# A change to a kernel

A Trainium2 kernel in Tile. Each change is traced through the code before it is run; then its result is given, and at the end why.

## The inputs

From the reference program:

~~~python
D_MODEL = 2048
BATCH = 1
SEQ = 512
DEPTH = 1
NORM_EPS = 1e-6
N_BRANCH = 4
BRANCH_WIDTH = D_MODEL // 2
NUM_BUCKETS = 32
MAX_DISTANCE = 128
A_QK_DIM = 64
A_V_DIM = 2 * A_QK_DIM
A_HEADS = BRANCH_WIDTH // A_V_DIM
A_WIDTH = A_HEADS * A_V_DIM
Q_BLOCK = 128
B_HEAD_DIM = 64
B_HEADS = BRANCH_WIDTH // B_HEAD_DIM
B_KV_HEADS = B_HEADS // 4
B_WIDTH = B_HEADS * B_HEAD_DIM
WINDOW = 128
C_HEAD_DIM = 64
C_HEADS = BRANCH_WIDTH // C_HEAD_DIM
C_WIDTH = C_HEADS * C_HEAD_DIM
C_GROUPS = 2
C_STATE = 128
C_CONV = 4
CHUNK = 128
C_CONV_CH = C_WIDTH + 2 * C_GROUPS * C_STATE
D_WIDTH = BRANCH_WIDTH
D_CONV = 31
IN_SPLITS = (
    2 * A_HEADS * A_QK_DIM, 2 * A_HEADS * A_QK_DIM, A_WIDTH, A_WIDTH,
    B_WIDTH, B_KV_HEADS * B_HEAD_DIM, B_KV_HEADS * B_HEAD_DIM, B_WIDTH,
    C_CONV_CH, C_HEADS, C_WIDTH,
    2 * D_WIDTH, D_WIDTH,
    N_BRANCH * D_MODEL,
)
N_IN = sum(IN_SPLITS)
kernel_name = "hybrid_diffattn_swa_ssd_conformer"
_first_inputs = setup_inputs
~~~

The reference program's inputs, by name, type and shape:

~~~text
x: float32 [1, 512, 2048]
norm_w: float32 [1, 2048]
w_in: float32 [1, 2048, 20496]
diff_lambda: float32 [1, 4, 64]
diff_subln_w: float32 [1, 128]
swa_sinks: float32 [1, 16]
ssd_conv_w: float32 [1, 4, 1536]
ssd_conv_b: float32 [1, 1536]
ssd_dt_bias: float32 [1, 16]
ssd_a_log: float32 [1, 16]
ssd_d: float32 [1, 16]
ssd_norm_w: float32 [1, 1024]
conf_conv_w: float32 [1, 31, 1024]
conf_conv_b: float32 [1, 1024]
conf_ln_w: float32 [1, 1024]
conf_ln_b: float32 [1, 1024]
w_branch: float32 [1, 4, 1024, 2048]
w_out: float32 [1, 2048, 2048]
rel_bias: float32 [32, 24]
final_norm_w: float32 [2048]
~~~

## The kernel

This version passes the check below.

~~~python
import math
from contextlib import ExitStack
import numpy as np
import concourse.bass as bass
import concourse.tile as tile
from concourse import mybir
from concourse._compat import with_exitstack
from concourse.masks import make_identity, make_upper_triangular
F32 = mybir.dt.float32
F32R = mybir.dt.float32r
BF16 = mybir.dt.bfloat16
AF = mybir.ActivationFunctionType
ALU = mybir.AluOpType
AX = mybir.AxisListType
PSUM = bass.MemoryType.PSUM
DRAM = bass.MemoryType.DRAM
P = 128
S = 512
D = 2048
NT = S // P
KT = D // P
BW = 1024
NB = BW // P
EPS = 1e-6
BIG = -1e30
LAM_INIT = 0.8 - 0.6 * math.exp(-0.3 * 0)
AQ, AK, AV, AG = 0, 1024, 2048, 3072
BQ, BK, BV, BG = 4096, 5120, 5376, 5632
CX, CB, CC = 6656, 7680, 7936
CDT, CZ = 8192, 8208
DV, DGT, DG = 9232, 10256, 11280
MG = 12304
GLA = 4
DLAG = 2
PLA = 6
def build_sequence():
    seq = []
    def proj(col):
        for half in range(2):
            seq.append(("p", col, half))
    def gates(br):
        def gate(c):
            proj(MG + br * D + c * P)
        for c in range(GLA):
            gate(c)
        for c in range(KT):
            seq.append(("u", br, c))
            if c + GLA < KT:
                gate(c + GLA)
    for g in range(2):
        proj(CB + g * P)
        proj(CC + g * P)
        for j in range(4):
            proj(CX + (g * 4 + j) * P)
        for j in range(4):
            proj(CZ + (g * 4 + j) * P)
    gates(2)
    for c in range(NB + DLAG):
        if c < NB:
            proj(DV + c * P)
            proj(DGT + c * P)
        if c >= DLAG:
            proj(DG + (c - DLAG) * P)
    gates(3)
    for h in range(8):
        proj(AQ + h * P)
        proj(AK + h * P)
        proj(AV + h * P)
        proj(AG + h * P)
    gates(0)
    for j in range(2):
        proj(BK + j * P)
        proj(BV + j * P)
    for j in range(8):
        proj(BQ + j * P)
        proj(BG + j * P)
    gates(1)
    for eb in range(3):
        for k2 in range(KT // 2):
            seq.append(("o", eb * S, k2 * 2, 2, S))
    for eh in range(2):
        for k4 in range(KT // 4):
            seq.append(("o", 3 * S + eh * 256, k4 * 4, 4, 256))
    return seq
@with_exitstack
def hybrid_trunk(ctx, tc, x, norm_w, w_in, diff_lambda, diff_subln_w, swa_sinks, ssd_conv_w,
                 ssd_conv_b, ssd_dt_bias, ssd_a_log, ssd_d, ssd_norm_w, conf_conv_w, conf_conv_b,
                 conf_ln_w, conf_ln_b, w_branch, w_out, rel_bias, final_norm_w, onehot, ext, out,
                 dbg=None):
    nc = tc.nc
    V, A, G, T = nc.vector, nc.scalar, nc.gpsimd, nc.tensor
    const = ctx.enter_context(tc.tile_pool(name="const", bufs=1))
    hp = ctx.enter_context(tc.tile_pool(name="hp", bufs=4))
    mp = ctx.enter_context(tc.tile_pool(name="mp", bufs=4))
    yp = ctx.enter_context(tc.tile_pool(name="yp", bufs=NB))
    wp = ctx.enter_context(tc.tile_pool(name="wp", bufs=3))
    tp = ctx.enter_context(tc.tile_pool(name="tp", bufs=12))
    sp = ctx.enter_context(tc.tile_pool(name="sp", bufs=4))
    ps = ctx.enter_context(tc.tile_pool(name="ps", bufs=1, space=PSUM))
    dram = ctx.enter_context(tc.tile_pool(name="dram", bufs=1, space=DRAM))
    def acc_tile():
        return ps.tile([P, S], F32, tag="acc", bufs=3, name="acc")
    def tr_tile():
        return ps.tile([P, S], F32, tag="tr", bufs=2, name="tr")
    def s_tile(m):
        return ps.tile([P, S], F32, tag=f"s{m}", name=f"s{m}")
    def o_tile():
        return ps.tile([P, S], F32, tag="o", name="o")
    def tmp(n=S):
        return tp.tile([P, 544], F32, tag="t", name="t")[:, :n]
    def keep(tag):
        return yp.tile([P, S], F32, tag=tag, name="keep_" + tag)
    def split(src, hi, lo):
        A.copy(hi, src)
        V.tensor_tensor(lo, src, hi.bitcast(F32), op=ALU.subtract)
    xt = []
    for t in range(NT):
        xx = mp.tile([P, D], F32, tag="m", name="xt")
        nc.sync.dma_start(xx, x[0, t * P:(t + 1) * P, :])
        xt.append(xx)
    nw4 = keep("yh")
    nc.scalar.dma_start(nw4[:4], bass.AP(norm_w.tensor, norm_w.offset, [[S, 4], [1, S]]))
    ident = const.tile([P, P], F32, name="ident")
    make_identity(nc, ident)
    mhalf = const.tile([P, 8], F32, name="mhalf")
    G.memset(mhalf, -0.5)
    tri = const.tile([P, P], F32, name="tri")
    anti = const.tile([P, P], F32, name="anti")
    ones = const.tile([P, P], F32, name="ones")
    rows = const.tile([P, 3, P], F32, name="rows")
    def pow_rstd(dst, src, n, scale):
        u = sp.tile([P, 8], F32, tag="pw", name="pw")
        V.tensor_scalar(u[:, :n], src, scale, EPS, op0=ALU.mult, op1=ALU.add)
        G.tensor_tensor(dst, u[:, :n], mhalf[:, :n], op=ALU.pow)
    nwb = []
    for r in range(4):
        pt = tr_tile() if r % 2 == 0 else s_tile(r // 2)
        T.matmul(pt, lhsT=ident[:4, r:r + 1].to_broadcast([4, P]), rhs=nw4[:4, :], start=True, stop=True)
        w = keep("yh")
        A.copy(w, pt)
        nwb.append(w)
    hhq = [hp.tile([P, 4, S], F32R, tag="hh", name="hh") for _ in range(4)]
    hlq = [hp.tile([P, 4, S], F32R, tag="hl", name="hl") for _ in range(4)]
    hh = [hhq[k // 4][:, k % 4, :] for k in range(KT)]
    hl = [hlq[k // 4][:, k % 4, :] for k in range(KT)]
    ssq = const.tile([P, NT, 2], F32, name="ssq")
    sst = const.tile([P, NT], F32, name="sst")
    rst = const.tile([P, NT], F32, name="rst")
    banks = [acc_tile, acc_tile, acc_tile, lambda: s_tile(0), lambda: s_tile(1), tr_tile, tr_tile, o_tile]
    for t in range(NT):
        for c in range(2):
            junk = tp.tile([P, 1088], BF16, tag="t", name="junk")[:, :2 * S]
            A.activation(junk, xt[t][:, c * 2 * S:(c + 1) * 2 * S], AF.Square, accum_out=ssq[:, t, c:c + 1])
        V.tensor_tensor(sst[:, t:t + 1], ssq[:, t, 0:1], ssq[:, t, 1:2], op=ALU.add)
        pow_rstd(rst[:, t:t + 1], sst[:, t:t + 1], 1, 1.0 / D)
        dg = tmp(P)
        V.tensor_scalar(dg, ident, rst[:, t:t + 1], None, op0=ALU.mult)
        for c in range(4):
            xw = keep("yl")
            (G if c == 3 else V).tensor_tensor(xw, xt[t][:, c * S:(c + 1) * S], nwb[c], op=ALU.mult)
            pt = banks[(t * 4 + c) % 8]()
            for b in range(4):
                T.matmul(pt[:, b * P:(b + 1) * P], lhsT=xw[:, b * P:(b + 1) * P], rhs=dg, start=True, stop=True)
            ptv = pt.rearrange("p (k r) -> p k r", k=4)
            hi = hhq[c][:, :, t * P:(t + 1) * P]
            A.copy(hi, ptv)
            V.tensor_tensor(hlq[c][:, :, t * P:(t + 1) * P], ptv, hi.bitcast(F32), op=ALU.subtract)
    make_upper_triangular(nc, tri, 1.0, True)
    G.memset(anti, 0.0)
    G.affine_select(anti, anti, [[1, P]], ALU.not_equal, 1.0, base=-(P - 1), channel_multiplier=1)
    G.memset(ones, 1.0)
    def bcast_row(ap, n, name, src=None):
        t = const.tile([P, n], F32, name=name)
        G.dma_start(t, bass.AP(ap.tensor, ap.offset, [[0, P], [1, n]]))
        return t
    VR = [("cb", ssd_conv_b, 12), ("fb", conf_conv_b, 8), ("lw", conf_ln_w, 8),
          ("lb", conf_ln_b, 8), ("sn", ssd_norm_w, 8), ("sl", diff_subln_w, 1), ("cw", ssd_conv_w, 48)]
    base, off = 0, {}
    for nm, ap, n in VR:
        G.dma_start(rows[base:base + n, 0, :], bass.AP(ap.tensor, ap.offset, [[P, n], [1, P]]))
        off[nm] = base
        base += n
    NV = base
    for a in range(2):
        G.dma_start(rows[:124, 1 + a, :],
                    bass.AP(conf_conv_w.tensor, conf_conv_w.offset + a * 124 * P, [[P, 124], [1, P]]))
    cols = const.tile([P, NV + 248], F32, name="cols")
    pt = tr_tile()
    T.transpose(pt[:, :NV], rows[:NV, 0, :], ident[:NV, :NV])
    for a in range(2):
        T.transpose(pt[:, (a + 1) * P:(a + 1) * P + 124], rows[:124, 1 + a, :], ident[:124, :124])
    V.tensor_copy(cols[:, :NV], pt[:, :NV])
    for a in range(2):
        V.tensor_copy(cols[:, NV + a * 124:NV + (a + 1) * 124], pt[:, (a + 1) * P:(a + 1) * P + 124])
    def col(nm, i):
        return cols[:, off[nm] + i:off[nm] + i + 1]
    seq = build_sequence()
    w_in_v = w_in[0].rearrange("(k p) n -> p k n", p=P)
    w_br_v = w_branch[0].rearrange("b (k p) n -> b p k n", p=P)
    w_out_v = w_out[0].rearrange("(k p) n -> p k n", p=P)
    pieces = {}
    last_w = []
    state = {"made": 0, "used": 0}
    def make_piece(i):
        key = seq[i]
        late = False
        if key[0] == "p":
            _, a, b = key
            src, sh = w_in_v[:, b * 8:(b + 1) * 8, a:a + P], [P, 8, P]
        elif key[0] == "u":
            _, a, b = key
            src, sh = w_br_v[a, :, :, b * P:(b + 1) * P], [P, 8, P]
        else:
            _, e0, k0, nk, ne = key
            src, sh = w_out_v[:, k0:k0 + nk, e0:e0 + ne], [P, nk, ne]
            late = e0 == 3 * S + 256
        raw = wp.tile(sh, F32, tag="wr", name="wr")
        nc.sync.dma_start(raw, src)
        if late:
            if not last_w:
                for _ in range(4):
                    last_w.append(mp.tile([P, 2, 4, 256], F32R, tag="m", name="last_w"))
            hi, lo = last_w[key[2] // 4][:, 0], last_w[key[2] // 4][:, 1]
        else:
            hi = wp.tile(sh, F32R, tag="wh", name="wh")
            lo = wp.tile(sh, F32R, tag="wl", name="wl")
        A.copy(hi, raw)
        V.tensor_tensor(lo, raw, hi.bitcast(F32), op=ALU.subtract)
        pieces[i] = (hi, lo)
    def next_piece(key):
        i = state["used"]
        assert seq[i] == key, (seq[i], key)
        state["used"] += 1
        while state["made"] < min(len(seq), i + PLA + 1):
            make_piece(state["made"])
            state["made"] += 1
        return pieces.pop(i)
    def gemm(acc, keys, xs):
        n = 0
        last = len(keys) * 8 - 1
        for key in keys:
            wh, wl = next_piece(key)
            for k in range(8):
                xh, xl = xs[n]
                T.matmul(acc, lhsT=wh[:, k, :], rhs=xh, start=(n == 0), stop=False)
                T.matmul(acc, lhsT=wh[:, k, :], rhs=xl, start=False, stop=False)
                T.matmul(acc, lhsT=wl[:, k, :], rhs=xh, start=False, stop=(n == last))
                n += 1
    hx = list(zip(hh, hl))
    def proj(c):
        acc = acc_tile()
        gemm(acc, [("p", c, 0), ("p", c, 1)], hx)
        return acc
    def silu_of(acc, dst):
        sg = tmp()
        A.activation(sg, acc, AF.Sigmoid)
        V.tensor_tensor(dst, acc, sg, op=ALU.mult)
    merged = [None] * KT
    def gates(br, ys, first):
        sgs = {}
        def gate(c):
            acc = proj(MG + br * D + c * P)
            sg = tmp()
            A.activation(sg, acc, AF.Sigmoid)
            sgs[c] = sg
        for c in range(GLA):
            gate(c)
        for c in range(KT):
            acc = acc_tile()
            gemm(acc, [("u", br, c)], ys)
            if first:
                if c % 4 == 0:
                    merged[c // 4] = mp.tile([P, 4, S], F32, tag="m", name="merged")
                V.tensor_tensor(merged[c // 4][:, c % 4, :], acc, sgs.pop(c), op=ALU.mult)
            else:
                u = tmp()
                V.tensor_tensor(u, acc, sgs.pop(c), op=ALU.mult)
                m = merged[c // 4][:, c % 4, :]
                G.tensor_tensor(m, m, u, op=ALU.add)
            if c + GLA < KT:
                gate(c + GLA)
    def y_pair():
        return (yp.tile([P, S], F32R, tag="yh", name="yh"), yp.tile([P, S], F32R, tag="yl", name="yl"))
    def dump(nm, ys):
        if dbg is not None and nm in dbg:
            for c, (hi, lo) in enumerate(ys):
                t = tmp()
                V.tensor_tensor(t, hi.bitcast(F32), lo.bitcast(F32), op=ALU.add)
                nc.sync.dma_start(dbg[nm][c * P:(c + 1) * P, :], t)
    def row_of_tokens(cols4):
        pt = tr_tile()
        for t in range(NT):
            T.matmul(pt[:, t * P:(t + 1) * P], lhsT=cols4[:, t:t + 1].to_broadcast([P, P]), rhs=ident,
                     start=True, stop=True)
        return pt
    alog = bcast_row(ssd_a_log, 16, "alog")
    dtb = bcast_row(ssd_dt_bias, 16, "dtb")
    drow = bcast_row(ssd_d, 16, "drow")
    neg_a = const.tile([P, 16], F32, name="neg_a")
    dcol = const.tile([P, 8], F32, name="dcol")
    dt = const.tile([P, 4, 16], F32, name="dt")
    acum = const.tile([P, 64], F32, name="acum")
    cdec = const.tile([P, 4, 16], F32, name="cdec")
    sdec = const.tile([P, 4, 16], F32, name="sdec")
    acum_d = dram.tile([64, P], F32, name="acum_d")
    def load_dt():
        raw = tmp(KT * 16).rearrange("p (k c) -> p k c", k=KT)
        G.dma_start(raw, w_in_v[:, :, CDT:CDT + 16])
        w = mp.tile([P, KT, P], F32R, tag="m", name="dtw")
        A.copy(w[:, :, 0:16], raw)
        V.tensor_tensor(w[:, :, 16:32], raw, w[:, :, 0:16].bitcast(F32), op=ALU.subtract)
        A.copy(w[:, :, 32:P].rearrange("p k (c n) -> p k c n", n=16), raw.unsqueeze(2).to_broadcast([P, KT, 6, 16]))
        return w
    def do_dt(w):
        acc = acc_tile()
        for k in range(KT):
            T.matmul(acc, lhsT=w[:, k, :], rhs=hh[k], start=(k == 0), stop=False)
            T.matmul(acc, lhsT=w[:, k, :], rhs=hl[k], start=False, stop=(k == KT - 1))
        draw = tmp()
        V.tensor_copy(draw[:32], acc[:32])
        pt = tr_tile()
        for t in range(NT):
            T.transpose(pt[:, t * 32:(t + 1) * 32], draw[:32, t * P:(t + 1) * P], ident[:32, :32])
        ptv = pt[:, :P].rearrange("p (t c) -> p t c", t=NT)
        lo = tmp(64).rearrange("p (t c) -> p t c", t=NT)
        V.tensor_copy(lo, ptv[:, :, 16:32])
        v = tmp(64).rearrange("p (t c) -> p t c", t=NT)
        V.tensor_tensor(v, ptv[:, :, 0:16], lo, op=ALU.add)
        V.tensor_tensor(v, v, dtb.unsqueeze(1).to_broadcast([P, NT, 16]), op=ALU.add)
        nabs = tmp(64).rearrange("p (t c) -> p t c", t=NT)
        V.tensor_scalar(nabs, v, -1.0, None, op0=ALU.mult)
        V.tensor_tensor(nabs, nabs, v, op=ALU.min)
        u = tmp(64).rearrange("p (t c) -> p t c", t=NT)
        A.activation(u, nabs, AF.Exp)
        den = tmp(64).rearrange("p (t c) -> p t c", t=NT)
        V.tensor_scalar(den, u, 2.0, None, op0=ALU.add)
        V.reciprocal(den, den)
        s1 = u
        V.tensor_tensor(s1, u, den, op=ALU.mult)
        s2 = den
        V.tensor_tensor(s2, s1, s1, op=ALU.mult)
        pl = nabs
        V.tensor_scalar(pl, s2, 2.0 / 17, 2.0 / 15, op0=ALU.mult, op1=ALU.add)
        for n in (13, 11, 9, 7, 5, 3, 1):
            V.tensor_tensor(pl, pl, s2, op=ALU.mult)
            V.tensor_scalar(pl, pl, 2.0 / n, None, op0=ALU.add)
        V.tensor_tensor(pl, pl, s1, op=ALU.mult)
        V.tensor_scalar(v, v, 0.0, None, op0=ALU.max)
        V.tensor_tensor(dt, v, pl, op=ALU.add)
        A.activation(neg_a, alog, AF.Exp)
        V.tensor_scalar(neg_a, neg_a, -1.0, None, op0=ALU.mult)
        da = tmp(64).rearrange("p (t c) -> p t c", t=NT)
        V.tensor_tensor(da, dt, neg_a.unsqueeze(1).to_broadcast([P, NT, 16]), op=ALU.mult)
        daf = da.rearrange("p t c -> p (t c)")
        pt = tr_tile()
        T.matmul(pt[:, 0:64], lhsT=tri, rhs=daf, start=True, stop=True)
        T.matmul(pt[:, 64:128], lhsT=ones, rhs=daf, start=True, stop=True)
        V.tensor_copy(acum, pt[:, 0:64])
        A.activation(cdec.rearrange("p t c -> p (t c)"), pt[:, 64:128], AF.Exp)
        sd = sdec.rearrange("p t c -> p (t c)")
        V.tensor_tensor(sd, pt[:, 64:128], acum, op=ALU.subtract)
        A.activation(sd, sd, AF.Exp)
        pt = tr_tile()
        T.transpose(pt[:64, :P], acum, ident)
        at = tmp(P)
        V.tensor_copy(at[:64], pt[:64, :P])
        G.dma_start(acum_d, at[:64])
        dv = drow.rearrange("p (c h) -> p c h", h=2)
        for hf in range(2):
            V.tensor_copy(dcol[hf * 64:(hf + 1) * 64, :], dv[hf * 64:(hf + 1) * 64, :, hf])
    def conv4(acc, ch, dst):
        pad = tmp(S + 3)
        G.memset(pad[:, 0:3], 0.0)
        A.copy(pad[:, 3:], acc)
        c = tmp()
        V.tensor_scalar(c, pad[:, 0:S], col("cw", ch), col("cb", ch), op0=ALU.mult, op1=ALU.add)
        for j in range(1, 4):
            V.scalar_tensor_tensor(c, pad[:, j:j + S], col("cw", j * 12 + ch), c, op0=ALU.mult, op1=ALU.add)
        sg = tmp()
        A.activation(sg, c, AF.Sigmoid)
        V.tensor_tensor(dst, c, sg, op=ALU.mult)
    ys_c = []
    dtw = load_dt()
    for g in range(2):
        bT, cT = tmp(), tmp()
        conv4(proj(CB + g * P), 8 + g, bT)
        conv4(proj(CC + g * P), 10 + g, cT)
        xT = []
        for j in range(4):
            xj = keep("yh")
            conv4(proj(CX + (g * 4 + j) * P), g * 4 + j, xj)
            xT.append(xj)
        if g == 0:
            do_dt(dtw)
        dtg = dt[:, :, g * 8:(g + 1) * 8]
        xdt = mp.tile([P, NT, S], F32, tag="m", name="xdt")
        xdec = mp.tile([P, NT, S], F32, tag="m", name="xdec")
        for j in range(4):
            pt = tr_tile()
            for t in range(NT):
                T.transpose(pt[:, t * P:(t + 1) * P], xT[j][:, t * P:(t + 1) * P], ident)
            V.tensor_tensor(xdt[:, :, j * P:(j + 1) * P].rearrange("p t (h d) -> p t h d", h=2),
                            pt.rearrange("p (t h d) -> p t h d", t=NT, h=2),
                            dtg[:, :, 2 * j:2 * j + 2].unsqueeze(3).to_broadcast([P, NT, 2, 64]), op=ALU.mult)
        for t in range(NT - 1):
            G.tensor_tensor(xdec[:, t, :].rearrange("p (h d) -> p h d", h=8),
                            xdt[:, t, :].rearrange("p (h d) -> p h d", h=8),
                            sdec[:, t, g * 8:(g + 1) * 8].unsqueeze(2).to_broadcast([P, 8, 64]), op=ALU.mult)
        btok = tmp(3 * P)
        pt = tr_tile()
        for t in range(NT - 1):
            T.transpose(pt[:, t * P:(t + 1) * P], bT[:, t * P:(t + 1) * P], ident)
        A.copy(btok, pt[:, :3 * P])
        prev = [None] * NT
        for t in range(NT - 1):
            st = s_tile(t % 2)
            T.matmul(st, lhsT=btok[:, t * P:(t + 1) * P], rhs=xdec[:, t, :], start=True, stop=True)
            pv = tmp()
            if t == 0:
                V.tensor_copy(pv, st)
            else:
                V.tensor_tensor(pv.rearrange("p (h d) -> p h d", h=8),
                                prev[t].rearrange("p (h d) -> p h d", h=8),
                                cdec[:, t, g * 8:(g + 1) * 8].unsqueeze(2).to_broadcast([P, 8, 64]), op=ALU.mult)
                V.tensor_tensor(pv, pv, st, op=ALU.add)
            prev[t + 1] = pv
        sz = []
        for j in range(4):
            z = keep("yl")
            silu_of(proj(CZ + (g * 4 + j) * P), z)
            sz.append(z)
        for t in range(NT):
            se = mp.tile([P, 2, 8, P], F32, tag="m", name="se")
            row = se[:, 1]
            G.dma_start(row, bass.AP(acum_d.tensor, acum_d.offset + (t * 16 + g * 8) * P,
                                     [[0, P], [P, 8], [1, P]]))
            for h in range(8):
                i = t * 16 + g * 8 + h
                V.tensor_scalar(se[:, 0, h, :], row[:, h, :], acum[:, i:i + 1], 0.0,
                                op0=ALU.subtract, op1=ALU.min)
            A.activation(se[:, 0], se[:, 0], AF.Exp)
            pc = tr_tile()
            T.matmul(pc[:, :P], lhsT=bT[:, t * P:(t + 1) * P], rhs=cT[:, t * P:(t + 1) * P],
                     start=True, stop=True)
            cbm = tmp(P)
            V.tensor_tensor(cbm, pc[:, :P], tri, op=ALU.mult)
            V.tensor_tensor(se[:, 0], se[:, 0], cbm.unsqueeze(1).to_broadcast([P, 8, P]), op=ALU.mult)
            if t > 0:
                A.activation(row, row, AF.Exp)
                G.tensor_tensor(row, row, cT[:, t * P:(t + 1) * P].unsqueeze(1).to_broadcast([P, 8, P]),
                                op=ALU.mult)
            po = o_tile()
            for h in range(8):
                j, hf = h // 2, h % 2
                o = po[hf * 64:(hf + 1) * 64, j * P:(j + 1) * P]
                T.matmul(o, lhsT=xdt[:, t, h * 64:(h + 1) * 64], rhs=se[:, 0, h, :],
                         start=True, stop=(t == 0))
                if t > 0:
                    T.matmul(o, lhsT=prev[t][:, h * 64:(h + 1) * 64], rhs=row[:, h, :],
                             start=False, stop=True)
            for j in range(4):
                xj = xT[j][:, t * P:(t + 1) * P]
                V.scalar_tensor_tensor(xj, xj, dcol[:, g * 4 + j:g * 4 + j + 1], po[:, j * P:(j + 1) * P],
                                       op0=ALU.mult, op1=ALU.add)
        sqs = tmp()
        for j in range(4):
            V.tensor_tensor(xT[j], xT[j], sz[j], op=ALU.mult)
            if j == 0:
                A.activation(sqs, xT[j], AF.Square)
            else:
                sq = tmp()
                A.activation(sq, xT[j], AF.Square)
                G.tensor_tensor(sqs, sqs, sq, op=ALU.add)
        pt = tr_tile()
        for t in range(NT):
            T.matmul(pt[:, t:t + 1], lhsT=sqs[:, t * P:(t + 1) * P], rhs=ones[:, 0:1], start=True, stop=True)
        rs = sp.tile([P, 8], F32, tag="rs", name="rs")
        pow_rstd(rs[:, :4], pt[:, :4], 4, 1.0 / 512)
        rb = row_of_tokens(rs)
        for j in range(4):
            y = tmp()
            V.scalar_tensor_tensor(y, xT[j], col("sn", g * 4 + j), rb, op0=ALU.mult, op1=ALU.mult)
            yh, yl = y_pair()
            split(y, yh, yl)
            ys_c.append((yh, yl))
    dump("c", ys_c)
    gates(2, ys_c, True)
    cv, sgd = [], []
    csum = const.tile([P, S], F32, name="csum")
    for c in range(NB + DLAG):
        if c < NB:
            vacc = proj(DV + c * P)
            gacc = proj(DGT + c * P)
            pad = tmp(S + 30)
            G.memset(pad[:, 0:30], 0.0)
            sg = tmp()
            A.activation(sg, gacc, AF.Sigmoid)
            V.tensor_tensor(pad[:, 30:], vacc, sg, op=ALU.mult)
            y = keep("yl")
            V.tensor_scalar(y, pad[:, 0:S], cols[:, NV + c:NV + c + 1], col("fb", c), op0=ALU.mult, op1=ALU.add)
            for j in range(1, 31):
                V.scalar_tensor_tensor(y, pad[:, j:j + S], cols[:, NV + j * 8 + c:NV + j * 8 + c + 1], y,
                                       op0=ALU.mult, op1=ALU.add)
            if c == 0:
                G.tensor_copy(csum, y)
            else:
                G.tensor_tensor(csum, csum, y, op=ALU.add)
            cv.append(y)
        if c >= DLAG:
            sg = keep("yh")
            silu_of(proj(DG + (c - DLAG) * P), sg)
            sgd.append(sg)
    pm = s_tile(0)
    T.matmul(pm, lhsT=ones, rhs=csum, start=True, stop=True)
    mean = tmp()
    A.activation(mean, pm, AF.Copy, scale=1.0 / BW)
    for c in range(NB):
        (G if c % 3 == 2 else V).tensor_tensor(cv[c], cv[c], mean, op=ALU.subtract)
        if c == 0:
            A.activation(csum, cv[c], AF.Square)
        else:
            sq = tmp()
            A.activation(sq, cv[c], AF.Square)
            V.tensor_tensor(csum, csum, sq, op=ALU.add)
    pt = tr_tile()
    for t in range(NT):
        T.matmul(pt[:, t:t + 1], lhsT=csum[:, t * P:(t + 1) * P], rhs=ones[:, 0:1], start=True, stop=True)
    rs = sp.tile([P, 8], F32, tag="rs", name="rs")
    pow_rstd(rs[:, :4], pt[:, :4], 4, 1.0 / BW)
    rb = row_of_tokens(rs)
    rbs = const.tile([P, S], F32, name="rbs")
    A.copy(rbs, rb)
    ys_d = []
    for c in range(NB):
        u = tmp()
        V.tensor_tensor(u, cv[c], rbs, op=ALU.mult)
        s2 = tmp()
        A.activation(s2, u, AF.Sigmoid, bias=col("lb", c), scale=col("lw", c))
        A.activation(u, u, AF.Identity, bias=col("lb", c), scale=col("lw", c))
        G.tensor_tensor(s2, s2, sgd[c], op=ALU.mult)
        V.tensor_tensor(u, u, s2, op=ALU.mult)
        yh, yl = y_pair()
        split(u, yh, yl)
        ys_d.append((yh, yl))
    dump("d", ys_d)
    gates(3, ys_d, False)
    rel = const.tile([P, 24], F32, name="rel")
    G.dma_start(rel[:32], rel_bias)
    G.dma_start(rel[32:34], ext)
    vec_d = dram.tile([24, 640], F32, name="vec_d")
    for a in range(2):
        n = 512 if a == 0 else 128
        oh = tmp(n)
        G.dma_start(oh[:34], onehot[:, a * 512:a * 512 + n])
        pt = tr_tile()
        T.matmul(pt[:24, :n], lhsT=rel[:34], rhs=oh[:34], start=True, stop=True)
        vb = tmp(n)
        V.tensor_copy(vb[:24], pt[:24, :n])
        G.dma_start(vec_d[:, a * 512:a * 512 + n], vb[:24])
    def reversed_blocks(ap):
        (ps_, pn), (st, _) = ap.ap
        return bass.AP(ap.tensor, ap.offset + st * (P - 1), [[ps_, pn], [st * P, NT], [-st, P]])
    def scaled_queries(acc):
        q = tmp()
        A.activation(q.rearrange("p (t r) -> p t r", t=NT), reversed_blocks(acc), AF.Copy, scale=0.125)
        return q
    def toeplitz(dst, head, start, n):
        G.dma_start(dst, bass.AP(vec_d.tensor, vec_d.offset + head * 640 + start, [[1, P], [1, n]]))
    dl = const.tile([P, 256], F32, name="dl")
    G.dma_start(dl, bass.AP(diff_lambda.tensor, diff_lambda.offset, [[0, P], [1, 256]]))
    dlv = dl.rearrange("p (m a d) -> p m a d", m=2, a=2)
    lp = const.tile([P, 2, 64], F32, name="lp")
    V.tensor_tensor(lp, dlv[:, :, 0, :], dlv[:, :, 1, :], op=ALU.mult)
    l2 = const.tile([P, 2], F32, name="l2")
    V.tensor_reduce(l2, lp, axis=AX.X, op=ALU.add)
    A.activation(l2, l2, AF.Exp)
    nlam = const.tile([P, 1], F32, name="nlam")
    V.tensor_tensor(nlam, l2[:, 1:2], l2[:, 0:1], op=ALU.subtract)
    V.tensor_scalar(nlam, nlam, -LAM_INIT, None, op0=ALU.add)
    slw = const.tile([P, 1], F32, name="slw")
    V.tensor_scalar(slw, col("sl", 0), 1.0 - LAM_INIT, None, op0=ALU.mult)
    ys_a = []
    for h in range(8):
        tb = tmp()
        toeplitz(tb, h, 0, S)
        kT, vT, vtok = tmp(), tmp(), tmp()
        qT = scaled_queries(proj(AQ + h * P))
        A.copy(kT, proj(AK + h * P))
        A.copy(vT, proj(AV + h * P))
        sg = keep("yl")
        silu_of(proj(AG + h * P), sg)
        pt = tr_tile()
        for t in range(NT):
            T.transpose(pt[:, t * P:(t + 1) * P], vT[:, t * P:(t + 1) * P], ident)
        A.copy(vtok, pt)
        po = o_tile()
        ss = sp.tile([P, 8], F32, tag="ss", name="ss")
        for i in range(NT):
            n = (i + 1) * P
            mx = sp.tile([P, 2], F32, tag="mx", name="mx")
            sm = sp.tile([P, 2], F32, tag="sm", name="sm")
            pr = []
            for m in range(2):
                pm = s_tile(m)
                T.matmul(pm[:, :n], lhsT=qT[m * 64:(m + 1) * 64, i * P:(i + 1) * P],
                         rhs=kT[m * 64:(m + 1) * 64, :n], start=True, stop=True)
                p = tmp()
                V.tensor_tensor_reduce(p[:, :n], pm[:, :n], tb[:, (3 - i) * P:(3 - i) * P + n], 1.0, -3e38,
                                       ALU.add, ALU.max, mx[:, m:m + 1])
                pr.append(p)
            V.tensor_scalar(mx, mx, -1.0, None, op0=ALU.mult)
            for m in range(2):
                A.activation(pr[m][:, :n], pr[m][:, :n], AF.Exp, bias=mx[:, m:m + 1],
                             accum_out=sm[:, m:m + 1])
            V.reciprocal(sm, sm)
            V.tensor_tensor(sm[:, 1:2], sm[:, 1:2], nlam, op=ALU.mult)
            V.tensor_scalar(pr[1][:, :n], pr[1][:, :n], sm[:, 1:2], None, op0=ALU.mult)
            V.scalar_tensor_tensor(pr[0][:, :n], pr[0][:, :n], sm[:, 0:1], pr[1][:, :n],
                                   op0=ALU.mult, op1=ALU.add)
            pt = tr_tile()
            for b in range(i + 1):
                T.transpose(pt[:, b * P:(b + 1) * P], pr[0][:, b * P:(b + 1) * P], ident)
            aT = tmp()
            A.copy(aT[:, :n], pt[:, :n])
            for b in range(i + 1):
                T.matmul(po[:, i * P:(i + 1) * P], lhsT=aT[:, b * P:(b + 1) * P],
                         rhs=vtok[:, b * P:(b + 1) * P], start=(b == 0), stop=(b == i))
        on = tmp()
        for i in range(NT):
            A.activation(on[:, i * P:(i + 1) * P], po[:, i * P:(i + 1) * P], AF.Square,
                         accum_out=ss[:, i:i + 1])
        rs = sp.tile([P, 8], F32, tag="rs", name="rs")
        pow_rstd(rs[:, :4], ss[:, :4], 4, 1.0 / P)
        V.tensor_tensor(on.rearrange("p (t e) -> p t e", t=NT), po.rearrange("p (t e) -> p t e", t=NT),
                        rs[:, :4].unsqueeze(2).to_broadcast([P, NT, P]), op=ALU.mult)
        pt = tr_tile()
        for t in range(NT):
            T.matmul(pt[:, t * P:(t + 1) * P], lhsT=on[:, t * P:(t + 1) * P], rhs=anti, start=True, stop=True)
        y = tmp()
        V.scalar_tensor_tensor(y, pt, slw, sg, op0=ALU.mult, op1=ALU.mult)
        yh, yl = y_pair()
        split(y, yh, yl)
        ys_a.append((yh, yl))
    dump("a", ys_a)
    gates(0, ys_a, False)
    sink = bcast_row(swa_sinks, 16, "sink")
    kd, vt = [], []
    for j in range(2):
        kacc = proj(BK + j * P)
        for m in range(2):
            kk = keep("yh")
            A.copy(kk[0:64], kacc[m * 64:(m + 1) * 64])
            V.tensor_copy(kk[64:128], kacc[m * 64:(m + 1) * 64])
            kd.append(kk)
        vT = tmp()
        A.copy(vT, proj(BV + j * P))
        pt = tr_tile()
        for t in range(NT):
            T.transpose(pt[:, t * P:(t + 1) * P], vT[:, t * P:(t + 1) * P], ident)
        vk = keep("yh")
        A.copy(vk, pt)
        vt.append(vk)
    ys_b = []
    for j in range(8):
        tb = tmp()
        for m in range(2):
            toeplitz(tb[:, m * 256:(m + 1) * 256], 8 + 2 * j + m, 256, 256)
        qT = scaled_queries(proj(BQ + j * P))
        sg = keep("yl")
        silu_of(proj(BG + j * P), sg)
        kv = j // 2
        kk, vk, vo = kd[kv], vt[kv // 2], (kv % 2) * 64
        po = o_tile()
        for n in range(NT):
            nb = 1 if n == 0 else 2
            nk = nb * P
            k0 = (n + 1 - nb) * P
            mx = sp.tile([P, 2], F32, tag="mx", name="mx")
            sm = sp.tile([P, 2], F32, tag="sm", name="sm")
            es = sp.tile([P, 2], F32, tag="es", name="es")
            p = tmp()
            for m in range(2):
                pm = s_tile(m)
                T.matmul(pm[:, :nk], lhsT=qT[m * 64:(m + 1) * 64, n * P:(n + 1) * P],
                         rhs=kk[m * 64:(m + 1) * 64, k0:k0 + nk], start=True, stop=True)
                V.tensor_tensor_reduce(p[:, m * 256:m * 256 + nk], pm[:, :nk],
                                       tb[:, (m + 1) * 256 - nk:(m + 1) * 256], 1.0, -3e38,
                                       ALU.add, ALU.max, mx[:, m:m + 1])
            V.tensor_tensor(mx, mx, sink[:, 2 * j:2 * j + 2], op=ALU.max)
            V.tensor_tensor(es, sink[:, 2 * j:2 * j + 2], mx, op=ALU.subtract)
            V.tensor_scalar(mx, mx, -1.0, None, op0=ALU.mult)
            for m in range(2):
                pp = p[:, m * 256:m * 256 + nk]
                A.activation(pp, pp, AF.Exp, bias=mx[:, m:m + 1], accum_out=sm[:, m:m + 1])
            A.activation(es, es, AF.Exp)
            V.tensor_tensor(sm, sm, es, op=ALU.add)
            V.reciprocal(sm, sm)
            for m in range(2):
                pp = p[:, m * 256:m * 256 + nk]
                V.tensor_scalar(pp, pp, sm[:, m:m + 1], None, op0=ALU.mult)
            pt = tr_tile()
            for m in range(2):
                for b in range(nb):
                    T.matmul(pt[:, (m * nb + b) * P:(m * nb + b + 1) * P],
                             lhsT=p[:, m * 256 + b * P:m * 256 + (b + 1) * P], rhs=anti, start=True, stop=True)
            pT = tmp()
            A.copy(pT[:, :2 * nk], pt[:, :2 * nk])
            for m in range(2):
                for b in range(nb):
                    kb = k0 // P + b
                    T.matmul(po[m * 64:(m + 1) * 64, n * P:(n + 1) * P],
                             lhsT=vk[:, kb * P + vo:kb * P + vo + 64],
                             rhs=pT[:, (m * nb + b) * P:(m * nb + b + 1) * P],
                             start=(b == 0), stop=(b == nb - 1))
        y = tmp()
        V.tensor_tensor(y, po, sg, op=ALU.mult)
        yh, yl = y_pair()
        split(y, yh, yl)
        ys_b.append((yh, yl))
    dump("b", ys_b)
    gates(1, ys_b, False)
    fw = []
    for eb in range(4):
        f = tmp()
        G.dma_start(f, bass.AP(final_norm_w.tensor, final_norm_w.offset + eb * S, [[0, P], [1, S]]))
        fw.append(f)
    mq = []
    for q in range(4):
        mq.append((hp.tile([P, 4, S], F32R, tag="hh", name="mh"), hp.tile([P, 4, S], F32R, tag="hl", name="ml")))
    for c in range(KT):
        split(merged[c // 4][:, c % 4, :], mq[c // 4][0][:, c % 4, :], mq[c // 4][1][:, c % 4, :])
    fs = const.tile([P, NT, 5], F32, name="fs")
    res = {}
    def out_mms(acc, k, t, wh, wl):
        mh = mq[k // 4][0][:, k % 4, t * P:(t + 1) * P]
        ml = mq[k // 4][1][:, k % 4, t * P:(t + 1) * P]
        T.matmul(acc, lhsT=mh, rhs=wh, start=(k == 0), stop=False)
        T.matmul(acc, lhsT=mh, rhs=wl, start=False, stop=False)
        T.matmul(acc, lhsT=ml, rhs=wh, start=False, stop=(k == KT - 1))
    def out_block(acc, t, eb, e1, n, i):
        r = res[t, eb][:, e1:e1 + n]
        V.tensor_tensor(r, r, acc, op=ALU.add)
        j = tmp(n)
        A.activation(j, r, AF.Square, accum_out=fs[:, t, i:i + 1])
        G.tensor_tensor(r, r, fw[eb][:, e1:e1 + n], op=ALU.mult)
    for eb in range(4):
        for t in range(NT):
            r = keep("yh" if t < 2 else "yl")
            nc.scalar.dma_start(r, x[0, t * P:(t + 1) * P, eb * S:(eb + 1) * S])
            res[t, eb] = r
    for eb in range(3):
        accs = [banks[(eb % 2) * 4 + t]() for t in range(NT)]
        for k2 in range(KT // 2):
            wh, wl = next_piece(("o", eb * S, k2 * 2, 2, S))
            for b in range(2):
                for t in range(NT):
                    out_mms(accs[t], k2 * 2 + b, t, wh[:, b, :], wl[:, b, :])
        for t in range(NT):
            out_block(accs[t], t, eb, 0, S, eb)
    accs = [banks[4 + t]() for t in range(NT)]
    for k4 in range(KT // 4):
        wh, wl = next_piece(("o", 3 * S, k4 * 4, 4, 256))
        for b in range(4):
            for t in range(NT):
                out_mms(accs[t][:, :256], k4 * 4 + b, t, wh[:, b, :], wl[:, b, :])
    for t in range(NT):
        out_block(accs[t][:, :256], t, 3, 0, 256, 3)
    ws = [next_piece(("o", 3 * S + 256, k4 * 4, 4, 256)) for k4 in range(KT // 4)]
    for t in range(NT):
        acc = banks[t]()
        for k in range(KT):
            out_mms(acc[:, :256], k, t, ws[k // 4][0][:, k % 4, :], ws[k // 4][1][:, k % 4, :])
        out_block(acc[:, :256], t, 3, 256, 256, 4)
        fq = sp.tile([P, 1], F32, tag="fq", name="fq")
        fr = sp.tile([P, 1], F32, tag="fr", name="fr")
        V.tensor_reduce(fq, fs[:, t, :], axis=AX.X, op=ALU.add)
        pow_rstd(fr, fq, 1, 1.0 / D)
        for eb in range(4):
            r = res[t, eb]
            if eb % 2 == 0:
                A.activation(r, r, AF.Copy, scale=fr)
            else:
                V.tensor_scalar(r, r, fr, None, op0=ALU.mult)
            (nc.sync if eb % 2 else nc.scalar).dma_start(out[0, t * P:(t + 1) * P, eb * S:(eb + 1) * S], r)
_INS = ["x", "norm_w", "w_in", "diff_lambda", "diff_subln_w", "swa_sinks", "ssd_conv_w", "ssd_conv_b",
        "ssd_dt_bias", "ssd_a_log", "ssd_d", "ssd_norm_w", "conf_conv_w", "conf_conv_b", "conf_ln_w",
        "conf_ln_b", "w_branch", "w_out", "rel_bias", "final_norm_w"]
_OUTS = [((1, 512, 2048), "float32")]
def shape_constants():
    buckets, exact, far = 32, 16, 128
    oh = np.zeros((34, 640), np.float32)
    for v in range(640):
        d = 511 - v
        if d < 0:
            oh[32, v] = 1.0
            continue
        if d < exact:
            b = d
        else:
            b = min(exact + int(math.log(d / exact) / math.log(far / exact) * (buckets - exact)), buckets - 1)
        oh[b, v] = 1.0
        if d >= 128:
            oh[33, v] = 1.0
    ext = np.zeros((2, 24), np.float32)
    ext[0, :] = BIG
    ext[1, 8:] = BIG
    return {"onehot": oh, "ext": ext}
def kernel(**inputs):
    import concourse.bacc as _bacc
    from concourse.bass_utils import run_bass_kernel_spmd as _run
    nc = _bacc.Bacc("TRN2", target_bir_lowering=False, num_devices=1)
    arrays, args = {}, []
    given = {n: np.ascontiguousarray(inputs[n]) for n in _INS}
    given.update(shape_constants())
    for name, a in given.items():
        arrays[f"in_{name}_dram"] = a
        args.append(nc.dram_tensor(f"in_{name}_dram", a.shape, mybir.dt.from_np(a.dtype), kind="ExternalInput").ap())
    for i, (shape, dtype) in enumerate(_OUTS):
        dt = mybir.dt.from_np(np.dtype(dtype))
        args.append(nc.dram_tensor(f"out_{i}_dram", shape, dt, kind="ExternalOutput").ap())
    with tile.TileContext(nc) as tc:
        hybrid_trunk(tc, *args)
    r = _run(nc, [arrays], core_ids=[0])
    return r.results[0]["out_0_dram"]
~~~

## The check

Each version is built for the chip and then run in the instruction-level simulator with its race detector on. The run must end, and the outputs must be finite and agree with the reference within bounds. A version can fail by a data race, a semaphore race, a deadlock, NaN or inf, wrong values, a read of memory that it has not written, or a refusal by the build. The simulator fills memory that was never written with NaN and refuses most reads of bytes that still belong to an earlier tile. Tile gives a tile its slot at its first write; tiles of one tag take their slots in the order in which the code first writes them, while other ready work may be reordered; a deadlock over slots is found when the kernel is built. The race detector takes semaphore waits and drains, with what follows from them, as order. Queue order serves between TensorE's matmuls and transposes, except in the row-tile case below; on another engine it does not order a compute instruction's write after an earlier compute instruction's read, whatever the distance. It also counts as data races, when nothing orders them, two engines on one PSUM bank and 32-partition quadrant, reads included; two matmuls from different row tiles of one tiling mode into one bank and quadrant; and two Pool instructions in which different Q7 cores both read or both write the same 16 partitions, the cores being counted from each operand's start partition. A wait on an engine's compute instruction covers its earlier compute instructions. Most reads of SBUF or PSUM bytes last written under another tensor's name are refused, padding included.

## Change 1, to the kernel above

~~~diff
--- before.py
+++ after.py
@@ -63,9 +63,11 @@
             proj(DG + (c - DLAG) * P)
     gates(3)
     for h in range(8):
+        if h % 4 == 0:
+            for k2 in range(KT // 2):
+                seq.append(("v", AV + h * P, k2 * 2, 2, S))
         proj(AQ + h * P)
         proj(AK + h * P)
-        proj(AV + h * P)
         proj(AG + h * P)
     gates(0)
     for j in range(2):
@@ -94,7 +96,7 @@
     mp = ctx.enter_context(tc.tile_pool(name="mp", bufs=4))
     yp = ctx.enter_context(tc.tile_pool(name="yp", bufs=NB))
     wp = ctx.enter_context(tc.tile_pool(name="wp", bufs=3))
-    tp = ctx.enter_context(tc.tile_pool(name="tp", bufs=12))
+    tp = ctx.enter_context(tc.tile_pool(name="tp", bufs=9))
     sp = ctx.enter_context(tc.tile_pool(name="sp", bufs=4))
     ps = ctx.enter_context(tc.tile_pool(name="ps", bufs=1, space=PSUM))
     dram = ctx.enter_context(tc.tile_pool(name="dram", bufs=1, space=DRAM))
@@ -110,6 +112,8 @@
         return tp.tile([P, 544], F32, tag="t", name="t")[:, :n]
     def keep(tag):
         return yp.tile([P, S], F32, tag=tag, name="keep_" + tag)
+    def hold(dt=F32):
+        return tp.tile([P, S], dt, tag="hd", bufs=7, name="hd")
     def split(src, hi, lo):
         A.copy(hi, src)
         V.tensor_tensor(lo, src, hi.bitcast(F32), op=ALU.subtract)
@@ -212,8 +216,8 @@
             src, sh = w_br_v[a, :, :, b * P:(b + 1) * P], [P, 8, P]
         else:
             _, e0, k0, nk, ne = key
-            src, sh = w_out_v[:, k0:k0 + nk, e0:e0 + ne], [P, nk, ne]
-            late = e0 == 3 * S + 256
+            src, sh = (w_in_v if key[0] == "v" else w_out_v)[:, k0:k0 + nk, e0:e0 + ne], [P, nk, ne]
+            late = key[0] == "o" and e0 == 3 * S + 256
         raw = wp.tile(sh, F32, tag="wr", name="wr")
         nc.sync.dma_start(raw, src)
         if late:
@@ -260,7 +264,7 @@
         sgs = {}
         def gate(c):
             acc = proj(MG + br * D + c * P)
-            sg = tmp()
+            sg = hold()
             A.activation(sg, acc, AF.Sigmoid)
             sgs[c] = sg
         for c in range(GLA):
@@ -486,7 +490,7 @@
     dump("c", ys_c)
     gates(2, ys_c, True)
     cv, sgd = [], []
-    csum = const.tile([P, S], F32, name="csum")
+    csum = hold()
     for c in range(NB + DLAG):
         if c < NB:
             vacc = proj(DV + c * P)
@@ -528,7 +532,7 @@
     rs = sp.tile([P, 8], F32, tag="rs", name="rs")
     pow_rstd(rs[:, :4], pt[:, :4], 4, 1.0 / BW)
     rb = row_of_tokens(rs)
-    rbs = const.tile([P, S], F32, name="rbs")
+    rbs = hold()
     A.copy(rbs, rb)
     ys_d = []
     for c in range(NB):
@@ -560,10 +564,32 @@
     def reversed_blocks(ap):
         (ps_, pn), (st, _) = ap.ap
         return bass.AP(ap.tensor, ap.offset + st * (P - 1), [[ps_, pn], [st * P, NT], [-st, P]])
-    def scaled_queries(acc):
-        q = tmp()
-        A.activation(q.rearrange("p (t r) -> p t r", t=NT), reversed_blocks(acc), AF.Copy, scale=0.125)
-        return q
+    def halves(m):
+        return slice(m * 64, (m + 1) * 64), slice((1 - m) * 64, (2 - m) * 64)
+    def queries(acc, at):
+        qs = []
+        for m in range(2):
+            own, other = halves(at[m])
+            q = tmp()
+            A.activation(q[own].rearrange("p (t r) -> p t r", t=NT), reversed_blocks(acc[halves(m)[0]]),
+                         AF.Copy, scale=0.125)
+            t = hold(F32R)
+            A.copy(t[own], q[own])
+            V.tensor_tensor(t[other], q[own], t[own].bitcast(F32), op=ALU.subtract)
+            qs.append(t)
+        return qs
+    def keys(acc, kk, klo):
+        k = tmp()
+        A.copy(k, acc)
+        for m in range(2):
+            own, other = halves(m)
+            A.copy(kk[m][own], k[own])
+            G.tensor_scalar(kk[m][other], k[own], 1.0, None, op0=ALU.mult)
+            V.tensor_tensor(klo[own], k[own], kk[m][own].bitcast(F32), op=ALU.subtract)
+    def scores(dst, qs, at, i, kk, klo, k0, n):
+        own = halves(at)[0]
+        T.matmul(dst[:, :n], lhsT=qs[:, i * P:(i + 1) * P], rhs=kk[:, k0:k0 + n], start=True, stop=False)
+        T.matmul(dst[:, :n], lhsT=qs[own, i * P:(i + 1) * P], rhs=klo[own, k0:k0 + n], start=False, stop=True)
     def toeplitz(dst, head, start, n):
         G.dma_start(dst, bass.AP(vec_d.tensor, vec_d.offset + head * 640 + start, [[1, P], [1, n]]))
     dl = const.tile([P, 256], F32, name="dl")
@@ -581,18 +607,32 @@
     V.tensor_scalar(slw, col("sl", 0), 1.0 - LAM_INIT, None, op0=ALU.mult)
     ys_a = []
     for h in range(8):
-        tb = tmp()
+        tb = hold()
         toeplitz(tb, h, 0, S)
-        kT, vT, vtok = tmp(), tmp(), tmp()
-        qT = scaled_queries(proj(AQ + h * P))
-        A.copy(kT, proj(AK + h * P))
-        A.copy(vT, proj(AV + h * P))
+        if h % 4 == 0:
+            accs = [banks[t]() for t in (0, 1, 2, 5)]
+            for k2 in range(KT // 2):
+                wh, wl = next_piece(("v", AV + h * P, k2 * 2, 2, S))
+                for b in range(2):
+                    k = k2 * 2 + b
+                    for t in range(NT):
+                        xh, xl = (hx[k][i][:, t * P:(t + 1) * P] for i in range(2))
+                        T.matmul(accs[t], lhsT=xh, rhs=wh[:, b, :], start=(k == 0), stop=False)
+                        T.matmul(accs[t], lhsT=xh, rhs=wl[:, b, :], start=False, stop=False)
+                        T.matmul(accs[t], lhsT=xl, rhs=wh[:, b, :], start=False, stop=(k == KT - 1))
+            vtok = []
+            for t in range(NT):
+                vv = keep("yh")
+                if t % 2 == 0:
+                    A.copy(vv, accs[t])
+                else:
+                    V.tensor_copy(vv, accs[t])
+                vtok.append(vv)
+        qs = queries(proj(AQ + h * P), (0, 1))
+        kk, klo = [hold(F32R), hold(F32R)], hold(F32R)
+        keys(proj(AK + h * P), kk, klo)
         sg = keep("yl")
         silu_of(proj(AG + h * P), sg)
-        pt = tr_tile()
-        for t in range(NT):
-            T.transpose(pt[:, t * P:(t + 1) * P], vT[:, t * P:(t + 1) * P], ident)
-        A.copy(vtok, pt)
         po = o_tile()
         ss = sp.tile([P, 8], F32, tag="ss", name="ss")
         for i in range(NT):
@@ -602,8 +642,7 @@
             pr = []
             for m in range(2):
                 pm = s_tile(m)
-                T.matmul(pm[:, :n], lhsT=qT[m * 64:(m + 1) * 64, i * P:(i + 1) * P],
-                         rhs=kT[m * 64:(m + 1) * 64, :n], start=True, stop=True)
+                scores(pm, qs[m], m, i, kk[m], klo, 0, max(n, 256))
                 p = tmp()
                 V.tensor_tensor_reduce(p[:, :n], pm[:, :n], tb[:, (3 - i) * P:(3 - i) * P + n], 1.0, -3e38,
                                        ALU.add, ALU.max, mx[:, m:m + 1])
@@ -624,7 +663,7 @@
             A.copy(aT[:, :n], pt[:, :n])
             for b in range(i + 1):
                 T.matmul(po[:, i * P:(i + 1) * P], lhsT=aT[:, b * P:(b + 1) * P],
-                         rhs=vtok[:, b * P:(b + 1) * P], start=(b == 0), stop=(b == i))
+                         rhs=vtok[b][:, (h % 4) * P:(h % 4 + 1) * P], start=(b == 0), stop=(b == i))
         on = tmp()
         for i in range(NT):
             A.activation(on[:, i * P:(i + 1) * P], po[:, i * P:(i + 1) * P], AF.Square,
@@ -646,12 +685,9 @@
     sink = bcast_row(swa_sinks, 16, "sink")
     kd, vt = [], []
     for j in range(2):
-        kacc = proj(BK + j * P)
-        for m in range(2):
-            kk = keep("yh")
-            A.copy(kk[0:64], kacc[m * 64:(m + 1) * 64])
-            V.tensor_copy(kk[64:128], kacc[m * 64:(m + 1) * 64])
-            kd.append(kk)
+        kk, klo = [yp.tile([P, S], F32R, tag="yh", name="kk") for _ in range(2)], hold(F32R)
+        keys(proj(BK + j * P), kk, klo)
+        kd += [(kk[m], klo) for m in range(2)]
         vT = tmp()
         A.copy(vT, proj(BV + j * P))
         pt = tr_tile()
@@ -662,14 +698,15 @@
         vt.append(vk)
     ys_b = []
     for j in range(8):
-        tb = tmp()
+        tb = hold()
         for m in range(2):
             toeplitz(tb[:, m * 256:(m + 1) * 256], 8 + 2 * j + m, 256, 256)
-        qT = scaled_queries(proj(BQ + j * P))
+        kv = j // 2
+        at = kv % 2
+        qs = queries(proj(BQ + j * P), (at, at))
         sg = keep("yl")
         silu_of(proj(BG + j * P), sg)
-        kv = j // 2
-        kk, vk, vo = kd[kv], vt[kv // 2], (kv % 2) * 64
+        (kk, klo), vk, vo = kd[kv], vt[kv // 2], at * 64
         po = o_tile()
         for n in range(NT):
             nb = 1 if n == 0 else 2
@@ -681,8 +718,7 @@
             p = tmp()
             for m in range(2):
                 pm = s_tile(m)
-                T.matmul(pm[:, :nk], lhsT=qT[m * 64:(m + 1) * 64, n * P:(n + 1) * P],
-                         rhs=kk[m * 64:(m + 1) * 64, k0:k0 + nk], start=True, stop=True)
+                scores(pm, qs[m], at, n, kk, klo, min(k0, 256), 256)
                 V.tensor_tensor_reduce(p[:, m * 256:m * 256 + nk], pm[:, :nk],
                                        tb[:, (m + 1) * 256 - nk:(m + 1) * 256], 1.0, -3e38,
                                        ALU.add, ALU.max, mx[:, m:m + 1])
~~~

### Trace

1. The hunks, in order.
 - `build_sequence`: eight `("v", …)` pieces at h = 0 and h = 4 replace the eight AV projections.
 - Pools: `tp` drops from 12 to 9 slots of tag `t`. `hold()` adds tag `hd`, 7 slots of [P, 512].
 - `make_piece`: "v" reads `w_in_v`, shape [P, 2, 512].
 - `gates`, `csum`, `rbs` and `tb` move to `hd`.
 - `scaled_queries` is replaced by `queries`, `keys` and `scores`, which use F32R hi/lo tiles.
 - A loop: V for four heads is computed token-major in banks acc×3 and `tr`, then copied to four `keep("yh")` tiles. The per-head V transpose goes.
 - B loop: `kk` goes in tag `yh` as F32R, `klo` in `hd`, and scores are 256 columns wide.

2. SBUF space per partition.
 - `const` without `csum` and `rbs`, tiles rounded to 32 bytes, is 8288.
 - `hp` 65536, `mp` 32768, `yp` 2·8·2048 = 32768, `wp` 9·4096 = 36864.
 - `tp` 9·2176 + 7·2048 = 33920, and `sp` 8 tags·4·32 = 1024.
 - The sum is 211168. The Trainium skill gives 224 KiB less 16 KiB of scratch, about 212992. It fits with about 1,600 bytes left.

3. Do the piece keys match? The sequence has `("v", AV + h * P, k2 * 2, 2, S)` for k2 = 0..7, before AQ. The loop calls `next_piece` with the same tuple before `queries(proj(AQ…))`. At h = 4 the column is 2048 + 512 = 2560, which ends at 3072 = AG. `late` requires "o", so "v" uses tags `wh` and `wl`. A piece is 2·512·4 = 4096 bytes, the existing slot size. The keys agree.

4. PSUM for V: `banks[t]` for 0, 1, 2, 5 gives three `acc` slots and one `tr`. Each [128, 512] output fills one bank, with start at k = 0 and stop at k = 15. The banks are free once the four copies have read them.

5. New operands. In `queries`, m = 0, at = (0, 1): `q[0:64]` is written, `t[0:64]` gets hi and `t[64:128]` gets lo; both subtract inputs start at partition 0. m = 1 mirrors this with both at 64. `keys` writes both halves of `kk[m]` and, over two trips, both halves of `klo`. `scores` therefore reads only written bytes: qhi·khi + qlo·khi, then qhi·klo. At i = 0 in A, `max(n, 256)` reads key columns 0..255, all written. In B, n = 3 has k0 = 256, so `min(k0, 256)` ends at 512; n = 0 uses 0..255. No gap in the reads.

6. Does tag `hd` fit? In gates at most four `sgs` are live. A head in A holds tb, two query tiles, two `kk` and one `klo`: six of seven. B holds two lasting `klo` plus three. It fits.

7. Does tag `t` with 9 fit in code order? `do_dt` has bT, cT, v, nabs, u, den and da live: seven. The state pass has bT, cT, btok and two `pv`, then bT, cT and three `pv`: five. The tail has four `fw` and one `j`. It fits when no tile is held up.

8. Does tag `yh` fit in branch A? `yp` has `bufs=NB`, and NB = 1024 // 128 = 8. The D branch's eight `ys_d` tiles leave after `gates(3)`.
 - h = 0: `vv = keep("yh")` four times, then `y_pair()` once. Five are live.
 - h = 1, 2, 3: one more pair each. Eight are live: four V tiles and `ys_a` 0..3.
 - h = 4: four new V tiles. The old four were last read by head 3's `rhs=vtok[b][…]` matmuls, so they free. Again eight are live.
 - Head 4's `yh` would be the ninth.
 The `ys_a` tiles are last read by `gates(0, ys_a, False)`, after all eight heads. The new V tiles are read through head 7, since each `vtok[b]` holds columns for heads 4..7. No slot frees before head 7's output matmuls.

9. Could heads 5..7 run ahead while head 4's `yh` waits? The blocked write is `A.copy(hi, src)` in `split`. Its `lo`, in tag `yl`, reads `hi`, so `yl` of head 4 cannot be written either.
 - Head 5's `sg = keep("yl")` comes later in the same tag. Tiles of one tag are first written in code order, so it waits for head 4's `yl`.
 - Head 5's scores and `po` do not need `sg`, but `V.scalar_tensor_tensor(y, pt, slw, sg, …)` does. So head 5's `y`, a tag `t` tile, is not written.
 - Head 6's first `q = tmp()` comes after that `y` in tag `t`, so it waits. Head 6 never starts its queries, nor does head 7.
 The cycle closes: `yh` of head 4 waits for V tiles to be released, V tiles wait for head 7's matmuls, head 7 waits behind head 5's `y`, and that waits for `yl` and then `yh` of head 4.

10. Does another line relieve tag `yh`? The old code had no V tiles there, because `vtok` was a `tmp()`, so branch A used exactly eight. The diff leaves `yp` at `bufs=NB`. Nothing frees `ys_a` early.

11. Remaining place, B: four `kk` (two per j) and two `vk` are six in `yh`, plus `ys_b` up to eight. The printed passing code has the same six. There `ys_b` 0 and 1 fill it to eight, `kd[0]` is released after head 1 and `kd[1]` after head 3, `vt[0]` too, so each pair finds a slot: heads 2 and 3 need two while only `kd[0]` has freed one, and head 3's wait lasts only until its own matmuls on `kd[1]` and `vt[0]` are done, which precede its `y_pair`. That place holds.

12. Weighing: the operands, reads, sums and SBUF space hold. The slot cycle of steps 8 and 9 follows from counts on every schedule and would be met when Tile schedules the kernel, before any simulation. The forecast is a deadlock over tag `yh` at head 4 of branch A.

Verdict before the run: it deadlocks (chance of passing: 4 in 100).

### Result

The version deadlocked.

~~~text
DeadlockException: Deadlock detected!
Tile yh_9627 (needed by I-9629, InstTensorCopy from kernel.py::118) is waiting for a slot of tag 'yh' (without tag= or offset=, a tile's tag is its name) of pool 'yp' (bufs=8); all of that tag's slots are held by keep_yh_9284, keep_yh_9286, keep_yh_9288, keep_yh_9290, yh_8011, yh_8352, yh_8693, yh_9034.
Tile acc_10118 (needed by I-10125, InstMatmult from kernel.py::249) is waiting for a slot of tag 'acc' (without tag= or offset=, a tile's tag is its name) of pool 'ps' (bufs=3); all of that tag's slots are held by acc_10048, acc_9777, acc_9974.
Tile wh_10007 (needed by I-10009, InstTensorCopy from kernel.py::231) is waiting for a slot of tag 'wh' (without tag= or offset=, a tile's tag is its name) of pool 'wp' (bufs=3); all of that tag's slots are held by wh_9780, wh_9810, wh_9977.
Tile wr_10119 (needed by I-10120, InstDMACopy from kernel.py::222) is waiting for a slot of tag 'wr' (without tag= or offset=, a tile's tag is its name) of pool 'wp' (bufs=3); all of that tag's slots are held by wr_10005, wr_10049, wr_10079.
If the tiles on a line above must be live at the same time, raise bufs= for their tag or give some of them another tag.
  line 857, in kernel: with tile.TileContext(nc) as tc:
~~~

## Trying a fix

Steps 8 and 9 found it: the message's yh_9627 is head 4's `yh`; keep_yh_9284 to keep_yh_9290 are the second V tiles, yh_8011 to yh_9034 `ys_a` 0..3. Tag `t` has room for four V tiles; the about 1,600 spare bytes cannot buy more `yh` slots.

~~~diff
--- before.py
+++ after.py
@@ -623,5 +623,5 @@
             vtok = []
             for t in range(NT):
-                vv = keep("yh")
+                vv = tmp()
                 if t % 2 == 0:
                     A.copy(vv, accs[t])
~~~

Branch A then needs eight `yh` slots for `ys_a` alone. Tag `t` holds four V tiles plus at most two `p` and one `aT`: seven of nine. The second V group is first written after head 3's last use. SBUF space is unchanged. In B, head 6's `yh` must wait for head 7's matmuls, as in the passing code. Remaining risk: races or values in the untried F32R `scores`, which the deadlock hid. Chance of passing: 83 in 100.

The patched version passed the check.

The pass confirms that the slot cycle is gone and that nothing it hid, `scores` included, fails the check; the patched version was not run on a chip. For the check, the patch cures the fault. It gives up slack: four of tag `t`'s nine slots stay held through four heads, so five are left for overlapping work. The count of seven is one too many for code order: `aT` is written after the last reads of both `p` tiles, so the peak there is four V tiles and two `p`, six. No run tested another hunk alone.

## Why change 1 failed

The rule that decides the case is that tiles of one tag are first written in code order, and a slot frees only after its tile's last reader. The check's statement gives the order. Before the change `vtok` was a `tmp()`, rebuilt for each head, so tag `yh` held nothing in branch A but the results kept until `gates(0, ys_a, False)`.

On a chip. The build stops while the instructions are being ordered, so no program exists and nothing reaches a chip.

The trace in hindsight. The forecast was right, and by the real cause. Step 8 decided it with its count of `yh` slots, and step 9's chain fits the stalled `acc` line. The patched version, which changes nothing but the tag of the V tiles, passes.

Step 7 is false in this count: "`do_dt` has bT, cT, v, nabs, u, den and da live: seven". `da` is written after `dt`, when v, nabs, u and den have had their last reads, so the peak there is six. It does not touch the finding. Recounted and correct: 8288 and 211168 bytes, and the columns 2560 to 3072.

Step 11's conclusion on branch B is borne out by both passing versions. Its count stops too early, though. At head 6, `kd[3]`, `vt[1]` and `ys_b` 0..5 already fill the eight slots, so that head's `yh` is a ninth and waits for head 7's matmuls. Those need no new `yh` or `yl` slot, so the wait ends.

To carry over. When a change puts a tile shared by several loop trips into a tag that also collects results kept for the whole loop, count the live tiles at each trip on which a group is held, the second group's included, taking each tile's last reader. Look for a tag whose count in code order leaves room for the whole group, and recount that tag with the group in it.
